# A change to a kernel

A Trainium2 kernel in raw Bass. Each change is traced through the code before it is run; then its result is given, and at the end why.

## The inputs

From the reference program:

~~~python
D_MODEL = 1024
BATCH = 1
SEQ = 256
DEPTH = 2
N_HEADS = 8
QK_NOPE_DIM = 128
QK_ROPE_DIM = 64
QK_DIM = QK_NOPE_DIM + QK_ROPE_DIM
V_HEAD_DIM = 128
Q_LORA_RANK = 384
KV_LORA_RANK = 256
ROPE_THETA = 10000.0
Q_BLOCK = 128
POOL_WINDOWS = (2, 4, 8, 16)
N_POOL_GROUPS = 4
POOL_GROUP_DIM = 128
POOL_DIM = N_POOL_GROUPS * POOL_GROUP_DIM
N_BRANCHES = 2
IN_DIM = POOL_DIM + Q_LORA_RANK + KV_LORA_RANK + QK_ROPE_DIM + N_BRANCHES * D_MODEL
SPLIT_POINTS = (POOL_DIM,
                POOL_DIM + Q_LORA_RANK,
                POOL_DIM + Q_LORA_RANK + KV_LORA_RANK,
                POOL_DIM + Q_LORA_RANK + KV_LORA_RANK + QK_ROPE_DIM)
D_FF = 2816
NORM_EPS = 1e-6
kernel_name = "macaron_gated_pool_mla_trunk"
_drawn_inputs = setup_inputs
def setup_inputs(seed: int = 0) -> dict:
    key = jax.random.key(seed)
    ks = jax.random.split(key, 24)
    f32 = jnp.float32
    def w(k, shape, fan_in):
        return jax.random.normal(k, shape, f32) * (fan_in ** -0.5)
    def gain(k, shape):
        return 1.0 + 0.02 * jax.random.normal(k, shape, f32)
    L, D = DEPTH, D_MODEL
    offsets = jax.random.randint(ks[1], (BATCH, 1), 0, 4096, dtype=jnp.int32)
    positions = offsets + jnp.arange(SEQ, dtype=jnp.int32)[None, :]
    return {
        "x": jax.random.normal(ks[0], (BATCH, SEQ, D), f32),
        "positions": positions,
        "norm_ffn1": gain(ks[2], (L, D)),
        "ffn1_up": w(ks[3], (L, D, 2 * D_FF), D),
        "ffn1_down": w(ks[4], (L, D_FF, D), D_FF),
        "norm_mix": gain(ks[5], (L, D)),
        "w_in": w(ks[6], (L, D, IN_DIM), D),
        "b_gate": 0.02 * jax.random.normal(ks[7], (L, N_BRANCHES * D), f32),
        "pool_maps": w(ks[8], (L, N_POOL_GROUPS, POOL_GROUP_DIM, POOL_GROUP_DIM), POOL_GROUP_DIM),
        "pool_scale": 1.0 + 0.1 * jax.random.normal(ks[9], (L, POOL_DIM), f32),
        "w_pool_proj": w(ks[10], (L, POOL_DIM, D), POOL_DIM),
        "q_latent_norm": gain(ks[11], (L, Q_LORA_RANK)),
        "w_uq": w(ks[12], (L, Q_LORA_RANK, N_HEADS * QK_DIM), Q_LORA_RANK),
        "kv_latent_norm": gain(ks[13], (L, KV_LORA_RANK)),
        "w_ukv": w(ks[14], (L, KV_LORA_RANK, N_HEADS * (QK_NOPE_DIM + V_HEAD_DIM)), KV_LORA_RANK),
        "w_attn_proj": w(ks[15], (L, N_HEADS * V_HEAD_DIM, D), N_HEADS * V_HEAD_DIM),
        "w_out": w(ks[16], (L, D, D), D),
        "norm_ffn2": gain(ks[17], (L, D)),
        "ffn2_up": w(ks[18], (L, D, 2 * D_FF), D),
        "ffn2_down": w(ks[19], (L, D_FF, D), D_FF),
        "final_norm": gain(ks[20], (D,)),
    }
def setup_inputs(seed=0):
    import zlib
    import numpy as np
    out = dict(_drawn_inputs(seed))
    spreads = {}
    factors = {'norm_ffn1': 4.667,
     'norm_mix': 4.07,
     'b_gate': 8.0,
     'q_latent_norm': 8.0,
     'kv_latent_norm': 8.0,
     'norm_ffn2': 5.67,
     'final_norm': 2.956}
    for name, (base, spread) in spreads.items():
        noise = np.random.default_rng([zlib.crc32(name.encode()), seed]).standard_normal(out[name].shape)
        drawn = base * np.exp(spread * noise) if base else spread * noise
        out[name] = __import__('jax').numpy.asarray(drawn.astype(out[name].dtype))
    for name, factor in factors.items():
        out[name] = (out[name] * factor).astype(out[name].dtype)
    return out
~~~

## The kernel

This version passes the check below. Parts that the changes do not touch are left out, as marked.

~~~python
import numpy as np
from contextlib import ExitStack
import concourse.bass as bass
from concourse import mybir
F32 = mybir.dt.float32
F32R = mybir.dt.float32r
I32 = mybir.dt.int32
ACT = mybir.ActivationFunctionType
ALU = mybir.AluOpType
AX = mybir.AxisListType
P = 128
S, D, DEPTH = 256, 1024, 2
TB = S // P
KD = D // P
HEADS, NOPE, ROPE, VD = 8, 128, 64, 128
QK = NOPE + ROPE
QR, KVR = 384, 256
# ... lines 18 to 36 left out
PAIRS = HEADS // 2
# ... lines 38 to 43 left out
M_PP = M_PAIR + 2 * PAIRS
# ... lines 45 to 62 left out
ROUND = 1.5 * 2.0 ** 23
TWO_PI = (6.28125, float(np.float32(0.0019350051879882812)), 3.0199159819344e-07)
PI_LOW = float(np.nextafter(np.float32(np.pi), np.float32(0)))
# ... lines 66 to 72 stand in the diff
GU_BANK, TR_BANK = 4, 6
NORM_T_BANK = ((6, 7), (0, 2))
MERGE_T_BANK = ((6, 7), (3, 1))
def shape_constants():
# ... lines 77 to 81 left out
    for g, w in enumerate(WINDOWS):
# ... lines 83 to 87 left out
    half = ROPE // 2
    freq = np.float32(THETA) ** (-np.arange(0, ROPE, 2, dtype=np.float32) / np.float32(ROPE))
    freq = freq.astype(np.float32)
    freq_f = np.tile(freq, 4)[:, None] * np.ones((1, QUAD), np.float32)
# ... lines 92 to 97 left out
class Event:
    def __init__(self, sem, per_layer, first=0):
        self.sem, self.per_layer, self.first = sem, per_layer, first
    def upto(self, layer, n):
        return layer * self.per_layer + (n + self.first)
def trunk(nc, x_in, positions, gains, ffn1_up, ffn1_down, w_in, b_gate, pool_maps, pool_scale,
          w_pool_proj, q_latent_norm, w_uq, kv_latent_norm, w_ukv, w_attn_proj, w_out,
          ffn2_up, ffn2_down, c_ident, c_causal, c_window, c_inv_count, c_rotary, out):
    with ExitStack() as ctx:
        def sb(name, shape, dt=F32):
            return ctx.enter_context(nc.sbuf_tensor(name, shape, dt))
        def sem(name):
            return ctx.enter_context(nc.semaphore(name))
        def event(name, per_layer, first=0):
            return Event(sem(name), per_layer, first)
        x = sb("x", [P, TB, D])
        xs = sb("xs", [P, TB, D])
        raw = sb("raw", [P, RING, GROUP])
        w_hi = sb("w_hi", [P, RING, GROUP], F32R)
        w_lo = sb("w_lo", [P, RING, GROUP], F32R)
        xT = sb("xT", [P, 2, KD, S], F32R)
        pair1 = sb("pair1", [P, 2, KD, S], F32R)
        small_T = sb("small_T", [P, 2, 4 * S], F32R)
        latT = sb("latT", [P, 2, 3 + 3, S], F32R)
        oT = sb("oT", [P, 2, HEADS, S], F32R)
        xp = sb("xp", [P, 2, PG * S], F32R)
        window = sb("window", [P, PG * (S + P)], F32R)
        gates = sb("gates", [P, TB, 2 * D])
        scores = sb("scores", [P, 2, 3 * S])
        ident = sb("ident", [P, P])
        causal = sb("causal", [P, 2 * P])
        inv_count = sb("inv_count", [P, PG, RAMP])
# ... lines 130 to 136 stand in the diff
        psum = ctx.enter_context(nc.psum_tensor("psum", [P, 8, N512], F32))
        silu_sb = scores[:, 0, 0:TB * CH].rearrange("p (t n) -> p t n", t=TB)
        act_sb = scores[:, 1, 0:TB * CH].rearrange("p (t n) -> p t n", t=TB)
        tmp = scores[:, :, :].rearrange("p a n -> p (a n)")[:, 0:PG * S]
        poolT = oT[:, :, 0:PG, :]
        tsum = xs[:, :, :].rearrange("p a n -> p (a n)")
# ... lines 143 to 147 left out
        qlat_s = xs[:, 0, 0:TB * QR].rearrange("p (t n) -> p t n", t=TB)
        kvlat_s = xs[:, 1, 0:TB * 3 * P].rearrange("p (t n) -> p t n", t=TB)
        rot_a = xs[:, 1, 3 * S:3 * S + TB * ROPE].rearrange("p (t n) -> p t n", t=TB)
        rot_b = xs[:, 1, 3 * S + TB * ROPE:3 * S + 2 * TB * ROPE].rearrange("p (t n) -> p t n", t=TB)
        qlT, kvT, krT = latT[:, :, 0:3, :], latT[:, :, 3:5, :], latT[:, :, 5, :]
        turn_t = turn[:, :, QUAD:].rearrange("p c (t n) -> p c t n", t=TB)
        def pair(p, part):
            if (p, part) == (2, VV):
                return oT[:, :, HEADS - 2:HEADS, :]
            buf = (xT, pair1)[p % 2]
            return buf[:, :, 2 * part:2 * part + 2, :]
        NSQ, NMS, NRS = 0, 2, 4
        LSQ, LMS, LRS = 6, 10, 14
# ... lines 161 to 186 left out
        w_hi_done = event("w_hi_done", GROUPS)
        w_lo_done = event("w_lo_done", GROUPS, RING)
        w_used = event("w_used", GROUPS, RING)
# ... lines 190 to 196 stand in the diff
        normed_late = [event(f"normed_late{t}", 3, 1) for t in range(TB)]
        norm_tr = event("norm_tr", 3 * QUARTERS, QUARTERS)
        norm_hi = event("norm_hi", 3 * QUARTERS, QUARTERS)
# ... lines 200 to 223 left out
        krot_step = event("krot_step", 4)
        lat_tr, lat_hi, lat_lo = event("lat_tr", 2 * TB), event("lat_hi", 2 * TB), event("lat_lo", 2 * TB)
        xp_hi, xp_lo = event("xp_hi", TB), event("xp_lo", TB)
        gate_done, gate_biased, gate_sig = event("gate_done", 4), event("gate_biased", 4 * TB), event("gate_sig", 4 * TB)
        pool_done, pool_scaled = event("pool_done", 1), event("pool_scaled", 2)
# ... lines 229 to 234 stand in the diff
        inv_done, prob_done = event("inv_done", PAIRS), event("prob_done", PAIRS)
        prob_tr, prob_hi, prob_lo = event("prob_tr", PAIRS), event("prob_hi", PAIRS), event("prob_lo", PAIRS)
        pv_done, o_hi, o_lo = event("pv_done", PAIRS), event("o_hi", PAIRS), event("o_lo", PAIRS)
# ... lines 238 to 242 left out
        def blk(t):
            return slice(t * P, (t + 1) * P)
        def flat(v, i):
            return v[:, i].rearrange("p a n -> p (a n)")
# ... lines 247 to 257 left out
        def half(h):
            return slice(h * N512, (h + 1) * N512)
        def part_count(p, part):
            return PART_ORDER.index((p, part)) + 1
# ... lines 262 to 287 left out
        def two(v):
            return v.rearrange("p (a n) -> p a n", a=2)
# ... lines 290 to 296 stand in the diff
            return psum[:, b:b + 2, :].rearrange("p b n -> p (b n)")
        def mix_source(m, L):
            def rows(w, a, k, c0, n):
                return w[L, a * P:(a + k) * P, c0:c0 + n].rearrange("(k p) n -> p k n", p=P)
            if m < M_KV:
                return rows(w_in, 4 * (m - M_Q), 4, C_Q, QR)
            if m < M_POOL:
                return rows(w_in, 4 * (m - M_KV), 4, C_KV, KVW)
            if m < M_G0:
                return rows(w_in, 4 * (m - M_POOL), 4, C_POOL, POOL)
            for c, m0 in enumerate((M_G0, M_G1, M_G2, M_G3)):
                if m0 <= m < m0 + 2:
                    return rows(w_in, 4 * (m - m0), 4, C_GATE + c * N512, N512)
            if m == M_MAPS:
                return pool_maps[L].rearrange("g c d -> c g d")
            if m < M_PP:
                p, kv = (m - M_PAIR) // 2, (m - M_PAIR) % 2
                return rows(w_ukv, 0, 2, p * N512, N512) if kv else rows(w_uq, 0, 3, p * 2 * QK, 2 * QK)
            if m < M_AP:
                return rows(w_pool_proj, 0, 4, (m - M_PP) * N512, N512)
# ... lines 317 to 338 left out
        def _(sp):
# ... lines 340 to 363 left out
            def ffn(L, f):
                q0 = f * FFN2_0 // RING
                if L == 0 and f == 0:
                    load_first(0)
                    for t in range(TB):
                        sp.dma_start(x[:, t, half(1)], x_in[0, blk(t), half(1)]).then_inc(x_landed[1][t], 16)
# ... lines 370 to 389 left out
            for t, h in ((0, 0), (0, 1), (1, 1)):
                sp.wait_ge(out_rows[h], t + 1)
                sp.dma_start(out_v[:, t, half(h)], xs[:, t, half(h)]).then_inc(out_landed, 16)
            sp.wait_ge(out_landed, 16 * TB * 2)
        @block.gpsimd
        def _(pool):
            def broadcast(dst, src, landed):
                return pool.dma_start(dst, src.to_broadcast(list(dst.shape))).then_inc(landed, 16)
# ... lines 398 to 400 left out
            def load_tables():
                pool.wait_ge(act_done.sem, act_done.upto(0, 4 * TB))
                pool.dma_start(freq, c_rotary).then_inc(pos_landed, 16)
                for i in range(4):
                    pool.dma_start(pos_f_i[i * HALF:(i + 1) * HALF, :],
                                   positions[0:1, i * QUAD:(i + 1) * QUAD].to_broadcast([HALF, QUAD])).then_inc(pos_landed, 16)
# ... lines 407 to 420 left out
            def rot_op(ins):
                step[0] += 1
                ins.then_inc(rot_step, 1)
                pool.wait_ge(rot_step, step[0])
# ... lines 425 to 431 left out
            def rotary_angles():
# ... lines 433 to 441 left out
                for unit in (1024.0, 1.0):
                    scalar(turns, angle, 1.0 / (2 * np.pi * unit), ALU.mult, ROUND, ALU.add)
                    scalar(turns, turns, -ROUND, ALU.add)
                    for c in TWO_PI:
                        scalar(product, turns, -c * unit, ALU.mult)
                        tensor(angle, product, angle, ALU.add)
                scalar(turn[:, 0, :], angle, QUARTER_TURN, ALU.add)
                scalar(turns, turn[:, 0, :], PI_LOW, ALU.is_gt, -2 * np.pi, ALU.mult)
                tensor(turn[:, 0, :], turn[:, 0, :], turns, ALU.add)
                scalar(turn[:, 0, :], turn[:, 0, :], PI_LOW, ALU.min, -PI_LOW, ALU.max)
                scalar(turn[:, 1, :], angle, PI_LOW, ALU.min, -PI_LOW, ALU.max)
                scalar(turn[:, 2, :], turn[:, 1, :], -1.0, ALU.mult)
                rot_op(pool.tensor_copy(window[:, :], window_f))
            def normalise(L, p):
                row, st = scores[:, p % 2, :], stat2[:, p % 2, :]
# ... lines 457 to 459 left out
                for cols, i, n in ((slice(0, 2 * S), 12, S), (slice(2 * S, 3 * S), 14, P)):
                    v = row[:, cols].rearrange("p (h n) -> p h n", h=2)
# ... lines 462 to 472 stand in the diff
                    pool.wait_ge(normed_late[t].sem, normed_late[t].upto(L, s))
                broadcast(gain[:, :], gains[bass.ds(L * 3 + s + 1, 1), :], gain_landed)
            pool.wait_ge(exponent_set, 2)
            def rest(L):
# ... lines 477 to 481 left out
                broadcast(lat_gain[:, QR:QR + KVR], kv_latent_norm[bass.ds(L, 1), :], latg_landed)
# ... lines 483 to 485 left out
                for i in range(2):
                    pool.wait_ge(lat_ms.sem, lat_ms.upto(L, i + 1))
                    rs = stat[:, LRS + 2 * i:LRS + 2 * i + 2]
# ... lines 489 to 494 stand in the diff
                normalise(L, 1)
                rope(L, 3)
                next_gain(L, 2)
                norm_rsqrt(L, 2)
            def last_rows():
                for t in range(TB):
                    pool.wait_ge(final_x, 2 * t + 1)
                    pool.tensor_tensor(xs[:, t, half(0)], x[:, t, half(0)], gain[:, half(0)],
                                       ALU.mult).then_inc(final_gained, 1)
# ... lines 504 to 516 left out
        def _(act):
# ... lines 518 to 524 left out
            def first_split(k):
                act.wait_ge(first_landed[1][k], 16)
                piece = slice(k * N512, (k + 1) * N512)
                act.activation(w_hi[:, 1, piece], raw[:, 1, piece],
                               ACT.Copy).then_inc(first_hi if k < 3 else w_hi_done.sem, 1)
            def first_norm(h, t):
# ... lines 531 to 534 left out
                act.activation(xT[:, 0, 4 * h:4 * h + 4, blk(t)], first_x(h, t), ACT.Copy).then_inc(norm_hi.sem, 1)
# ... lines 536 to 542 left out
            def begin():
                act.sem_inc(w_hi_done.sem, 1)
                act.wait_ge(gain_turned, 1)
                act.activation(gain_T, psum[:, 1, 0:KD], ACT.Copy).then_inc(gain_kept, 1)
# ... lines 547 to 565 left out
            def high(L, after, n, dst, src, done):
                act.wait_ge(after.sem, after.upto(L, n))
                act.activation(dst, src, ACT.Copy).then_inc(done.sem, 1)
# ... lines 569 to 604 left out
            def plainB(L, f, d):
# ... lines 606 to 609 left out
                act.activation(w_hi[:, 1, B21 * N512:], raw[:, 1, B21 * N512:], ACT.Copy).then_inc(plainB_hi.sem, 1)
            def sumB_half(L, f, d, i):
                cols = slice(2 * i * N512, 2 * (i + 1) * N512)
                act.wait_ge(sumB_step.sem, sumB_step.upto(L, (f * SEVEN + d) * 3 + (1, 3)[i]))
                act.activation(tsum_hi[:, cols], tsum[:, cols], ACT.Copy).then_inc(sumB_hi.sem, 1)
# ... lines 615 to 619 left out
            def ffn(L, f):
# ... lines 621 to 646 left out
                high(L, plainA_hi, f * (SEVEN + 1) + SEVEN + 1, m1, psum[:, 4, :], m1_copied)
# ... lines 648 to 654 left out
                    split(L + 1, 0, 0, None, 1)
                hidden(L, f, j)
            def operands(L, p, which):
# ... lines 658 to 664 stand in the diff
                    part_products(act, L, p, part)
# ... lines 666 to 675 stand in the diff
                st = stat2[:, p % 2, :]
                act.wait_ge(bias_done.sem, bias_done.upto(L, p + 1))
                for i, (cols, bank) in enumerate(zip(ROWS, (6, 6, 7, 7))):
                    n = cols.stop - cols.start
                    src = psum[:, bank, (i % 2) * n:(i % 2 + 1) * n]
                    last = act.activation(row[:, cols], src, ACT.Exp, scale=SCALE,
                                          bias=st[:, 4 + i:5 + i], accum_out=st[:, 8 + i:9 + i])
                last.then_inc(exp_done.sem, 1)
            def probs(L, p):
                high(L, prob_tr, p + 1, small_T[:, 0, 0:3 * S], banks(0)[:, 0:3 * S], prob_hi)
            def heads_out(L, p):
                high(L, pv_done, p + 1, flat(oT[:, :, 2 * p:2 * p + 2, :], 0), psum[:, 0, :], o_hi)
# ... lines 688 to 692 left out
            def latent_squares(L, i):
                done, m, bank, dst, n = ((q_done, M_Q, 4, qlat_s, QR), (kv_done, M_KV, 2, kvlat_s, KVR))[i]
# ... lines 695 to 700 left out
            def latent(L, i):
                for t in range(TB):
                    high(L, lat_tr, 2 * i + t + 1, latT[:, 0, 3 * i:3 * i + 3, blk(t)],
# ... lines 704 to 713 stand in the diff
                latent_squares(L, 0)
                split_mix(L, 4)
                split_mix(L, 5)
# ... lines 717 to 719 left out
                for t in range(TB):
                    products(act, L, xp_done, 0, t, MIX0 + M_POOL + 1)
                    act.activation(xpt[:, 0, t, :], psum[:, 6 + t, :], ACT.Copy, scale=rstd(t)).then_inc(xp_hi.sem, 1)
                split_mix(L, 8)
                if L == 0:
                    act.wait_ge(rot_step, ROT_STEPS)
                    act.activation(turn[:, :, :], turn[:, :, :], ACT.Sin).then_inc(rotary_ready, 1)
# ... lines 727 to 733 left out
                high(L, pool_scaled, 1, flat(poolT, 0), tmp, pool_hi)
# ... lines 735 to 799 left out
            for t in range(TB):
                act.dma_start(x[:, t, half(0)], x_in[0, blk(t), half(0)]).then_inc(x_landed[0][t], 16)
# ... lines 802 to 826 left out
            for t in range(TB):
# ... lines 828 to 835 left out
                act.activation(xs[:, t, half(0)], xs[:, t, half(0)], ACT.Copy, scale=rstd(t)).then_inc(out_rows[0], 1)
            act.wait_ge(out_rows[0], TB)
            act.dma_start(out_v[:, 1, half(0)], xs[:, 1, half(0)]).then_inc(out_landed, 16)
        @block.vector
        def _(dve):
            def mul_add(dst, a, c, b):
                return dve.scalar_tensor_tensor(out=dst, in0=a, scalar=c, in1=b, op0=ALU.mult, op1=ALU.add)
            def times(dst, a, b):
                return dve.tensor_tensor(dst, a, b, ALU.mult)
            def minus(dst, a, b):
                return dve.tensor_tensor(dst, a, b, ALU.subtract)
# ... lines 847 to 856 left out
            def low(L, high_done, n, dst, src, hi, done):
                dve.wait_ge(high_done.sem, high_done.upto(L, n))
                minus(dst, src, hi.bitcast(F32)).then_inc(done.sem, 1)
            def update(L, s, h, t):
                y_ready(dve, L, s, h, t)
                bank = 2 * t + h
                mul_add(x[:, t, half(h)], psum[:, bank, :], 1.0 if s == 2 else 0.5,
                        x[:, t, half(h)]).then_inc(x_ready.sem, 1)
                dve.wait_ge(x_ready.sem, x_ready.upto(L, quarter(s, h, t)))
                times(xs[:, t, half(h)], x[:, t, half(h)], gain[:, half(h)]).then_inc(normed_sem(h, t), 1)
            def normed_sem(h, t):
                return normed_late[t].sem if h else normed.sem
            def mean_squares(L, s):
                for t in range(TB):
                    dve.wait_ge(sq_done.sem, sq_done.upto(L, TB * s + t + 1))
                    dve.tensor_scalar(stat[:, NMS + t:NMS + t + 1], stat[:, NSQ + t:NSQ + t + 1], 1.0 / D, EPS,
                                      ALU.mult, ALU.add).then_inc(ms_done.sem, 1)
# ... lines 874 to 904 left out
            def first_gained(h, t):
                dve.wait_ge(norm_tr.sem, norm_tr.upto(0, quarter(0, h, t)))
                dve.tensor_tensor(first_x(h, t), tr_view(NORM_T_BANK[h][t]),
                                  gain_T[:, 4 * h:4 * h + 4].unsqueeze(2).to_broadcast([P, 4, P]),
                                  ALU.mult).then_inc(normed_sem(h, t), 1)
            def first_mean(h, t):
                c = LSQ + 2 * t + h
                part = stat[:, LMS + t:LMS + t + 1]
                if h:
                    dve.wait_ge(sq_done.sem, sq_done.upto(0, t + 1))
                    dve.wait_ge(first_part, t + 1)
                    mul_add(stat[:, NMS + t:NMS + t + 1], stat[:, c:c + 1], 1.0 / D, part).then_inc(ms_done.sem, 1)
                else:
                    dve.wait_ge(first_sq, t + 1)
                    dve.tensor_scalar(part, stat[:, c:c + 1], 1.0 / D, EPS, ALU.mult, ALU.add).then_inc(first_part, 1)
# ... lines 920 to 955 left out
            def last_rows():
                dve.wait_ge(gain_landed, DEPTH * 3 * 16)
                for t in range(TB):
                    for h in range(2):
# ... lines 960 to 964 left out
                        mul_add(x[:, t, half(h)], psum[:, 2 * t + h, :], 0.5, x[:, t, half(h)]).then_inc(final_x, 1)
# ... lines 966 to 970 left out
            def final_mean(t):
                c, part = LSQ + 2 * t, stat[:, LMS + t:LMS + t + 1]
                dve.wait_ge(final_sq, 2 * t + 1)
                dve.tensor_scalar(part, stat[:, c:c + 1], EPS, None, ALU.add).then_inc(final_part, 1)
                dve.wait_ge(final_sq, 2 * t + 2)
                dve.wait_ge(final_part, t + 1)
                dve.tensor_tensor(stat[:, NMS + t:NMS + t + 1], stat[:, c + 1:c + 2], part, ALU.add).then_inc(final_ms, 1)
            def final_scale(t):
                dve.wait_ge(final_rstd, t + 1)
                dve.scalar_tensor_tensor(out=xs[:, t, half(1)], in0=x[:, t, half(1)], scalar=rstd(t),
                                         in1=gain[:, half(1)], op0=ALU.mult, op1=ALU.mult).then_inc(out_rows[1], 1)
# ... lines 982 to 998 left out
            def hidden_rows(L, f, j, t):
                n = (f * NCH + j) * TB + t + 1
                dve.wait_ge(silu_done.sem, silu_done.upto(L, n))
                dve.scalar_tensor_tensor(out=act_sb[:, t, :], in0=psum[:, gu_bank(j, t), CH:2 * CH], scalar=rstd(t),
                                         in1=silu_sb[:, t, :], op0=ALU.mult, op1=ALU.mult).then_inc(act_done.sem, 1)
# ... lines 1004 to 1016 left out
            def addA(L, f, d):
# ... lines 1018 to 1023 left out
                minus(tile(S3), tile(A11), tile(A21)).then_inc(sumA_step.sem, 1)
                dve.wait_ge(sumA_step.sem, sumA_step.upto(L, n + 1))
                minus(tile(S2), tile(S1), tile(A11)).then_inc(sumA_step.sem, 1)
                dve.wait_ge(sumA_step.sem, sumA_step.upto(L, n + 2))
                minus(tile(S4), tile(A12), tile(S2)).then_inc(sumA_step.sem, 1)
# ... lines 1029 to 1031 left out
            def plainB(L, f, d):
# ... lines 1033 to 1035 left out
                minus(w_lo[:, 1, rest], raw[:, 1, rest], w_hi[:, 1, rest].bitcast(F32)).then_inc(plainB_lo.sem, 1)
# ... lines 1037 to 1043 left out
            def addB_second(L, f, d):
                n = (f * SEVEN + d) * 3
                dve.wait_ge(sumB_step.sem, sumB_step.upto(L, n + 1))
                minus(quad(tsum, T2), quad(raw[:, 1, :], B22), quad(tsum, T1)).then_inc(sumB_step.sem, 1)
                dve.wait_ge(sumB_step.sem, sumB_step.upto(L, n + 2))
                minus(quad(tsum, T4), quad(raw[:, 1, :], B21), quad(tsum, T2)).then_inc(sumB_step.sem, 1)
# ... lines 1050 to 1052 left out
            def sumB_half(L, f, d, i):
                cols = slice(2 * i * N512, 2 * (i + 1) * N512)
                dve.wait_ge(sumB_hi.sem, sumB_hi.upto(L, (f * SEVEN + d) * 2 + i + 1))
                minus(tsum_lo[:, cols], tsum[:, cols], tsum_hi[:, cols].bitcast(F32)).then_inc(sumB_lo.sem, 1)
# ... lines 1057 to 1062 left out
            def into_x(L, f, n, t, h, src, after):
                if after:
                    dve.wait_ge(joined.sem, joined.upto(L, 8 * f + after))
                mul_add(x[:, t, half(h)], src, 0.5, x[:, t, half(h)]).then_inc(joined.sem, 1)
            def join_first(L, f):
# ... lines 1068 to 1070 left out
                dve.tensor_tensor(u2, psum[:, 6, :], m1, ALU.add).then_inc(joined.sem, 1)
                dve.wait_ge(joined.sem, joined.upto(L, 8 * f + 2))
                dve.tensor_tensor(u3, psum[:, 7, :], u2, ALU.add).then_inc(joined.sem, 1)
# ... lines 1074 to 1129 left out
            def latent_norm(L, i):
# ... lines 1131 to 1133 left out
                for t in range(TB):
                    c = LRS + 2 * i + t
                    last = dve.scalar_tensor_tensor(out=dst[:, t, 0:n], in0=psum[:, bank + t, 0:n],
                                                    scalar=stat[:, c:c + 1], in1=lat_gain[:, g0:g0 + n],
                                                    op0=ALU.mult, op1=ALU.mult)
                last.then_inc(lat_normed.sem, 1)
            def latent_mean_squares(L, i):
                n = (QR, KVR)[i]
                dve.wait_ge(lat_sq.sem, lat_sq.upto(L, 2 * i + 2))
                dve.tensor_scalar(stat[:, LMS + 2 * i:LMS + 2 * i + 2], stat[:, LSQ + 2 * i:LSQ + 2 * i + 2],
                                  1.0 / n, EPS, ALU.mult, ALU.add).then_inc(lat_ms.sem, 1)
            def rotate_key(L):
                h = ROPE // 2
                k = kvlat_s[:, :, KVR:KVR + ROPE]
                for t in range(TB):
                    last = dve.tensor_scalar(k[:, t, :], psum[:, 2 + t, KVR:KVR + ROPE], rstd(t), None, ALU.mult)
                last.then_inc(krot_step.sem, 1)
                dve.wait_ge(krot_step.sem, krot_step.upto(L, 1))
                dve.wait_ge(rotary_ready, 1)
                for i in range(2):
                    times(rot_a[:, :, i * h:(i + 1) * h], k[:, :, i * h:(i + 1) * h], turn_t[:, 0, :, :])
                times(rot_b[:, :, 0:h], k[:, :, h:], turn_t[:, 2, :, :])
# ... lines 1156 to 1166 stand in the diff
                        psum[:, (4, 2)[i] + t, 0:3 * P].rearrange("p (k n) -> p k n", k=3),
                        latT[:, 0, 3 * i:3 * i + 3, blk(t)], lat_lo)
            def pool_scale_rows(L, i):
                products(dve, L, pool_done, 0, i, MIX0 + M_MAPS)
                src = banks(6)
                if i == 0:
                    sums, means = (v.rearrange("p (g n) -> p g n", g=PG) for v in (src, tmp))
                    times(means[:, :, 0:RAMP], sums[:, :, 0:RAMP], inv_count[:, :, :])
                    last = times(means[:, :, RAMP:], sums[:, :, RAMP:],
                                 inv_count[:, :, RAMP - 1:RAMP].to_broadcast([P, PG, S - RAMP]))
                else:
                    scale = pscale[:, bass.ds(L, 1), :].rearrange("p l g -> p (l g)")
                    last = dve.tensor_tensor(tmp.rearrange("p (g n) -> p g n", g=PG),
                                             src.rearrange("p (g n) -> p g n", g=PG),
                                             scale.unsqueeze(2).to_broadcast([P, PG, S]), ALU.mult)
                last.then_inc(pool_scaled.sem, 1)
            def pool_low(L, i):
                dst = (poolT, mixT)[i]
                low(L, pool_hi, i + 1, flat(dst, 1), tmp, flat(dst, 0), pool_lo)
            def operands(L, p, which):
# ... lines 1187 to 1194 stand in the diff
                dve.reciprocal(st[:, 12:16], st[:, 8:12]).then_inc(inv_done.sem, 1)
                dve.wait_ge(inv_done.sem, inv_done.upto(L, p + 1))
                for i, cols in enumerate(ROWS):
                    last = dve.tensor_scalar(row[:, cols], row[:, cols], st[:, 12 + i:13 + i], None, ALU.mult)
                last.then_inc(prob_done.sem, 1)
            def maxima(L, p):
# ... lines 1201 to 1204 left out
                for i, (bank, n) in enumerate(((6, S), (6, S), (7, P), (7, P))):
                    src = psum[:, bank, (i % 2) * n:(i % 2 + 1) * n]
                    last = dve.tensor_tensor_reduce(src, src, causal[:, 2 * P - n:], 1.0, LOWEST, ALU.add, ALU.max,
# ... lines 1208 to 1210 left out
                dve.tensor_scalar(st[:, 4:8], st[:, 0:4], -SCALE, None, ALU.mult).then_inc(bias_done.sem, 1)
            def probs(L, p):
                low(L, prob_hi, p + 1, small_T[:, 1, 0:3 * S], banks(0)[:, 0:3 * S], small_T[:, 0, 0:3 * S], prob_lo)
# ... lines 1214 to 1216 left out
            def gate_a(L, n):
                for t in range(TB):
                    g = gates[:, t, n * N512:(n + 1) * N512]
                    products(dve, L, a_done, n, t, MIX0 + M_PP + n)
                    times(g, g, psum[:, 2 + 2 * n + t, :]).then_inc(a_gated.sem, 1)
            def gate_b(L, n):
                for t in range(TB):
# ... lines 1224 to 1228 left out
                    dve.tensor_tensor(xs[:, t, cols], xs[:, t, cols], gates[:, t, cols], ALU.add).then_inc(merged.sem, 1)
# ... lines 1230 to 1232 left out
            def mixer(L):
# ... lines 1234 to 1243 left out
                for t in range(TB):
                    dve.wait_ge(xp_hi.sem, xp_hi.upto(L, t + 1))
                    dve.scalar_tensor_tensor(out=xpt[:, 1, t, :], in0=psum[:, 6 + t, :], scalar=rstd(t),
                                             in1=xpt[:, 0, t, :].bitcast(F32), op0=ALU.mult,
# ... lines 1248 to 1265 left out
                split_mix(L, 15)
                split_mix(L, 16)
# ... lines 1268 to 1284 stand in the diff
                maxima(L, 1)
# ... lines 1286 to 1292 stand in the diff
                operands(L, 3, (QRO,))
                scale(L, 2)
                heads_out(L, 1)
                operands(L, 3, (VV,))
# ... lines 1297 to 1331 left out
        def _(pe):
            def passes(dst, a_hi, a_lo, b_hi, b_lo, first, last):
                nc.tensor.matmul(dst, a_hi, b_hi, start=first, stop=False)
                nc.tensor.matmul(dst, a_hi, b_lo, start=False, stop=False)
                return nc.tensor.matmul(dst, a_lo, b_hi, start=False, stop=last)
            def wait(ev, L, n):
                pe.wait_ge(ev.sem, ev.upto(L, n))
# ... lines 1339 to 1358 left out
            def project(w, width, bank, a, stat_T, halves, done=None, before=None, piece=None):
                hi, lo = w
                for t in range(TB):
                    if before is not None:
                        before(t)
                    for k in range(4):
# ... lines 1365 to 1367 left out
                        last = passes(psum[:, bank[t], 0:width], stat_T[:, 0, 4 * a + k, blk(t)],
                                      stat_T[:, 1, 4 * a + k, blk(t)], hi[:, cols], lo[:, cols],
                                      first=(a == 0 and k == 0), last=(a == halves - 1 and k == 3))
# ... lines 1371 to 1429 left out
            def seven(d, which):
                for a, kind, b, bank in which:
                    hi, lo = ((w_hi[:, 1, :], w_lo[:, 1, :]), (tsum_hi, tsum_lo))[kind]
                    tile = slice(a * P, (a + 1) * P)
                    last = passes(psum[:, bank, :], small_T[:, 0, tile], small_T[:, 1, tile], quad(hi, b), quad(lo, b),
                                  first=(isinstance(d, int) and d == 0),
# ... lines 1436 to 1449 left out
            def ffn(L, f):
# ... lines 1451 to 1516 left out
                else:
                    down(L, f, q0 + NCH - 1, 2, NCH - 1, turn_next)
                    turn_norm(L, 2 * f + 1, 0, 1)
# ... lines 1520 to 1525 stand in the diff
                hi, lo = mix_weights(L, M_PAIR + 2 * p)
                for part, tile0, count in ((QN, 0, 2), (QRO, 2, 1)):
                    free(L, p, part)
                    for i in range(count):
                        for k in range(3):
                            cols = slice(k * QW + (tile0 + i) * P, k * QW + (tile0 + i + 1) * P)
                            last = passes(psum[:, 2 + part, i * S:(i + 1) * S], hi[:, cols], lo[:, cols],
                                          qlT[:, 0, k, :], qlT[:, 1, k, :], first=(k == 0), last=(k == 2))
                    if part == QN:
                        last.then_inc(part_done.sem, 1)
                last.then_inc(w_used.sem, 1)
            def pair_keys(L, p):
                hi, lo = mix_weights(L, M_PAIR + 2 * p + 1)
                free(L, p, KN)
                for i in range(2):
                    for k in range(2):
                        cols = slice(k * N512 + i * 2 * P, k * N512 + i * 2 * P + P)
                        last = passes(psum[:, 2 + KN, i * S:(i + 1) * S], hi[:, cols], lo[:, cols],
                                      kvT[:, 0, k, :], kvT[:, 1, k, :], first=(k == 0), last=(k == 1))
# ... lines 1545 to 1548 left out
                for t in range(TB):
                    for k in range(2):
                        last = passes(psum[:, 2 + VV, t * S:(t + 1) * S].rearrange("p (h n) -> p h n", h=2),
                                      kvT[:, 0, k, blk(t)], kvT[:, 1, k, blk(t)],
                                      values(hi, k), values(lo, k), first=(k == 0), last=(k == 1))
                last.then_inc(w_used.sem, 1)
            def pair_scores(L, p):
                wait(part_lo, L, part_count(p, QRO))
# ... lines 1557 to 1560 left out
                q, qr, k = pair(p, QN), pair(p, QRO), pair(p, KN)
                for t, bank, n in ((1, 6, S), (0, 7, P)):
                    for i in range(2):
# ... lines 1564 to 1571 stand in the diff
                if p:
                    wait(o_lo, L, p)
                row = scores[:, p % 2, :]
                for i in range(2):
                    for dst, src in ((psum[:, 0, i * S:i * S + P], 2 * S + i * P),
                                     (psum[:, 0, i * S + P:(i + 1) * S], i * S),
                                     (psum[:, 1, i * P:(i + 1) * P], i * S + P)):
                        last = nc.tensor.transpose(dst, row[:, src:src + P], ident[:, :])
                last.then_inc(prob_tr.sem, 1)
            def pair_values(L, p):
                wait(prob_lo, L, p + 1)
                wait(part_lo, L, part_count(p, VV))
                v = pair(p, VV)
                for i in range(2):
                    c = slice(i * P, (i + 1) * P)
                    passes(psum[:, 0, i * S:(i + 1) * S], v[:, 0, 0, c], v[:, 1, 0, c],
                           small_T[:, 0, i * S:(i + 1) * S], small_T[:, 1, i * S:(i + 1) * S], first=True, last=False)
                    late = slice(2 * S + i * P, 2 * S + (i + 1) * P)
                    last = passes(psum[:, 0, i * S + P:(i + 1) * S], v[:, 0, 1, c], v[:, 1, 1, c],
                                  small_T[:, 0, late], small_T[:, 1, late], first=False, last=True)
                last.then_inc(pv_done.sem, 1)
            def latent(L, i):
                bank, src = ((4, qlat_s), (2, kvlat_s))[i]
                wait(lat_normed, L, i + 1)
                if i:
                    wait(krot_step, L, 4)
# ... lines 1598 to 1624 left out
            def mixer(L):
# ... lines 1626 to 1634 left out
                pe.wait_ge(rotary_ready, 1)
# ... lines 1636 to 1651 left out
                pair_values(L, 0)
                pair_keys(L, 3)
                turn_probs(L, 1)
                pair_scores(L, 2)
# ... lines 1656 to 1661 stand in the diff
                pair_scores(L, 3)
                w = mix_weights(L, M_PP + 1)
                wait(part_lo, L, part_count(3, VV))
# ... lines 1665 to 1675 left out
                wait(o_lo, L, PAIRS)
# ... lines 1677 to 1711 left out
def kernel(**inputs):
# ... lines 1713 to 1716 left out
    rows = [inputs[name][layer] for layer in range(DEPTH) for name in ("norm_ffn1", "norm_mix", "norm_ffn2")]
# ... lines 1718 to 1726 left out
~~~

## The check

Each version is built for the chip and then run in the instruction-level simulator with its race detector on. The run must end, and the outputs must be finite and agree with the reference within bounds. A version can fail by a data race, a semaphore race, a deadlock, NaN or inf, wrong values, a read of memory that it has not written, or a refusal by the build. The simulator fills memory that was never written with NaN and refuses most reads of bytes that still belong to an earlier tile. The race detector takes semaphore waits and drains, with what follows from them, as order. Queue order serves between TensorE's matmuls and transposes, except in the row-tile case below; on another engine it does not order a compute instruction's write after an earlier compute instruction's read, whatever the distance. It also counts as data races, when nothing orders them, two engines on one PSUM bank and 32-partition quadrant, reads included; two matmuls from different row tiles of one tiling mode into one bank and quadrant; and two Pool instructions in which different Q7 cores both read or both write the same 16 partitions, the cores being counted from each operand's start partition. A wait on an engine's compute instruction covers its earlier compute instructions. Most reads of SBUF or PSUM bytes last written under another tensor's name are refused, padding included.

## Change 1, to the kernel above

~~~diff
--- before.py
+++ after.py
@@ -66,7 +66,7 @@
 QUAD = S // 4
 HALF = ROPE // 2
 ROT_STEPS = 4 + TB + 2 * 8 + 7
-TURN_ROWS = (0, 0, 1, 2)
+TURN_ROWS = ((0, 0), (2, 1))
 QN, QRO, KN, VV = range(4)
 PART_ORDER = [(p, part) for p in range(2) for part in (QN, KN, VV, QRO)]
 PART_ORDER += [(2, QN), (2, KN), (2, VV), (2, QRO), (3, QN), (3, KN), (3, QRO), (3, VV)]
@@ -130,7 +130,7 @@
         gain = sb("gain", [P, D])
         lat_gain = sb("lat_gain", [P, QR + KVR])
         hid_sums = sb("hid_sums", [P, 2, S])[:, :, :]
-        rot_f = sb("rot_f", [P, S])
+        rot_f = sb("rot_f", [P, 2, S])
         turn = sb("turn", [P, 3, 2 * QUAD])
         pscale = sb("pscale", [P, DEPTH, PG])
         stat = sb("stat", [P, 32])
@@ -190,7 +190,7 @@
         seen_set = sem("seen_set")
         exponent_set, pos_landed = sem("exponent_set"), sem("pos_landed")
         out_rows = [sem(f"out_rows{h}") for h in range(2)]
-        rot_step, rotary_ready = sem("rot_step"), sem("rotary_ready")
+        rot_step, rotary_ready, turns_doubled = sem("rot_step"), sem("rotary_ready"), sem("turns_doubled")
         QUARTERS = 2 * TB
         x_ready = event("x_ready", 3 * QUARTERS, QUARTERS)
         normed = event("normed", 3 * TB, TB)
@@ -229,6 +229,7 @@
         pool_hi, pool_lo = event("pool_hi", 2), event("pool_lo", 2)
         part_done = event("part_done", 2 * PAIRS)
         rope_in, rope_done = event("rope_in", PAIRS), event("rope_done", PAIRS)
+        rope_cos, rope_sin = event("rope_cos", PAIRS), event("rope_sin", PAIRS)
         part_hi, part_lo = event("part_hi", 4 * PAIRS), event("part_lo", 4 * PAIRS)
         score_done = event("score_done", PAIRS)
         max_done, bias_done, exp_done = event("max_done", PAIRS), event("bias_done", PAIRS), event("exp_done", PAIRS)
@@ -290,7 +291,11 @@
         def gu_group(f, j):
             return f * FFN2_0 + (1 if isinstance(j, int) and j == 0 else 3 * j)
         def rope_rows(p):
-            return xs[:, p % 2, half(1)]
+            rows = xs[:, p % 2, half(1)]
+            return rows[:, 0:S], rows[:, S:2 * S]
+        def stacked(p, i, low):
+            h = i ^ low
+            return pair(p, QRO)[h * ROPE:(h + 1) * ROPE, 0, i, :]
         def part_products(eng, L, p, part):
             products(eng, L, part_done, 2 * p + part // 2, part % 2, MIX0 + M_PAIR + 2 * p + part // 2)
         def banks(b):
@@ -462,11 +467,16 @@
                     last = pool.tensor_tensor(v, v, st[:, i:i + 2].unsqueeze(2).to_broadcast([P, 2, n]), ALU.mult)
                 last.then_inc(prob_done.sem, 1)
             def rope(L, p):
-                both = rope_rows(p).rearrange("p (h n) -> p h n", h=2)
+                q, swapped = rope_rows(p)
                 pool.wait_ge(rope_in.sem, rope_in.upto(L, p + 1))
+                pool.wait_ge(turns_doubled, 16)
+                pool.tensor_tensor(swapped, swapped, rot_f[:, 1, :], ALU.mult).then_inc(rope_sin.sem, 1)
+                pool.wait_ge(rope_cos.sem, rope_cos.upto(L, p + 1))
+                pool.wait_ge(rope_sin.sem, rope_sin.upto(L, p + 1))
+                pool.tensor_tensor(q, q, swapped, ALU.add).then_inc(rope_done.sem, 1)
+            def double_turns():
                 pool.wait_ge(rotary_ready, 2)
-                pool.tensor_tensor(both, both, rot_f[:, :].unsqueeze(1).to_broadcast([P, 2, S]),
-                                   ALU.mult).then_inc(rope_done.sem, 1)
+                pool.dma_start(rot_f[ROPE:P], rot_f[0:ROPE]).then_inc(turns_doubled, 16)
             def next_gain(L, s):
                 pool.wait_ge(normed.sem, normed.upto(L, normed_count(s, TB - 1)))
                 for t in range(TB):
@@ -489,6 +499,8 @@
                     rsqrt(rs, stat[:, LMS + 2 * i:LMS + 2 * i + 2], 2, lat_rstd.sem)
                     pool.wait_ge(lat_rstd.sem, lat_rstd.upto(L, i + 1))
                     pool.tensor_tensor(rs, rs, stat[:, NRS:NRS + TB], ALU.mult).then_inc(lat_scale.sem, 1)
+                if L == 0:
+                    double_turns()
                 rope(L, 0)
                 rope(L, 1)
                 rope(L, 2)
@@ -658,7 +670,10 @@
                 for part in which:
                     src = psum[:, 2 + part, :]
                     if part == QRO:
-                        high(L, rope_done, p + 1, flat(pair(p, part), 0), rope_rows(p), part_hi)
+                        act.wait_ge(rope_done.sem, rope_done.upto(L, p + 1))
+                        for i in range(2):
+                            last = act.activation(stacked(p, i, 0), rope_rows(p)[0][i * ROPE:(i + 1) * ROPE], ACT.Copy)
+                        last.then_inc(part_hi.sem, 1)
                         continue
                     if part == VV and p == 3:
                         act.wait_ge(pv_done.sem, pv_done.upto(L, p - 1))
@@ -666,10 +681,9 @@
                     act.activation(flat(pair(p, part), 0), src, ACT.Copy).then_inc(part_hi.sem, 1)
             def rope_copy(L, p):
                 part_products(act, L, p, QRO)
-                for i in range(2):
-                    for r in range(2):
-                        last = act.activation(rope_rows(p)[r * ROPE:(r + 1) * ROPE, i * S:(i + 1) * S],
-                                              psum[i * ROPE:(i + 1) * ROPE, 2 + QRO, 0:S], ACT.Copy)
+                for i in range(4):
+                    last = act.activation(rope_rows(p)[1][i * HALF:(i + 1) * HALF],
+                                          psum[(i ^ 1) * HALF:((i ^ 1) + 1) * HALF, 2 + QRO, 0:S], ACT.Copy)
                 last.then_inc(rope_in.sem, 1)
             def softmax(L, p):
                 row = scores[:, p % 2, :]
@@ -704,10 +718,11 @@
                          psum[:, (4, 2)[i] + t, 0:3 * P].rearrange("p (k n) -> p k n", k=3), lat_hi)
             def spread_turns():
                 act.wait_ge(rotary_ready, 1)
-                for c, row in enumerate(TURN_ROWS):
-                    for i in range(4):
-                        last = act.activation(rot_f[c * HALF:(c + 1) * HALF, i * QUAD:(i + 1) * QUAD],
-                                              turn[i * HALF:(i + 1) * HALF, row, 0:QUAD], ACT.Copy)
+                for c, rows in enumerate(TURN_ROWS):
+                    for b, row in enumerate(rows):
+                        for i in range(4):
+                            last = act.activation(rot_f[b * HALF:(b + 1) * HALF, c, i * QUAD:(i + 1) * QUAD],
+                                                  turn[i * HALF:(i + 1) * HALF, row, 0:QUAD], ACT.Copy)
                 last.then_inc(rotary_ready, 1)
             def mixer(L):
                 split_mix(L, 3)
@@ -1156,11 +1171,8 @@
                 times(rot_b[:, :, h:], k[:, :, 0:h], turn_t[:, 1, :, :]).then_inc(krot_step.sem, 1)
                 dve.wait_ge(krot_step.sem, krot_step.upto(L, 2))
                 dve.tensor_tensor(k, rot_a, rot_b, ALU.add).then_inc(krot_step.sem, 1)
-                for i in range(2):
-                    c = KVR + ROPE + i * h
-                    last = dve.tensor_tensor(kvlat_s[:, :, c:c + h], rot_a[:, :, (1 - i) * h:(2 - i) * h],
-                                             rot_b[:, :, (1 - i) * h:(2 - i) * h], ALU.add)
-                last.then_inc(krot_step.sem, 1)
+                dve.tensor_tensor(kvlat_s[:, :, KVR + ROPE:KVR + 2 * ROPE], rot_a, rot_b,
+                                  ALU.add).then_inc(krot_step.sem, 1)
             def latent(L, i):
                 for t in range(TB):
                     low(L, lat_hi, 2 * i + t + 1, latT[:, 1, 3 * i:3 * i + 3, blk(t)],
@@ -1187,8 +1199,18 @@
                 for part in which:
                     src = psum[:, 2 + part, :]
                     if part == QRO:
-                        src = rope_rows(p)
+                        dve.wait_ge(part_hi.sem, part_hi.upto(L, part_count(p, part)))
+                        for i in range(2):
+                            last = minus(stacked(p, i, 1), rope_rows(p)[0][i * ROPE:(i + 1) * ROPE],
+                                         stacked(p, i, 0).bitcast(F32))
+                        last.then_inc(part_lo.sem, 1)
+                        continue
                     low(L, part_hi, part_count(p, part), flat(pair(p, part), 1), src, flat(pair(p, part), 0), part_lo)
+            def rope_cosine(L, p):
+                part_products(dve, L, p, QRO)
+                if L == 0 and p == 0:
+                    dve.wait_ge(turns_doubled, 16)
+                times(rope_rows(p)[0], psum[:, 2 + QRO, 0:S], rot_f[:, 0, :]).then_inc(rope_cos.sem, 1)
             def scale(L, p):
                 row, st = scores[:, p % 2, :], stat2[:, p % 2, :]
                 dve.wait_ge(exp_done.sem, exp_done.upto(L, p + 1))
@@ -1268,17 +1290,20 @@
                 gate(L, 3)
                 split_mix(L, 17)
                 operands(L, 0, (QN,))
+                rope_cosine(L, 0)
                 split_mix(L, 18)
                 operands(L, 0, (KN, VV))
                 split_mix(L, 19)
                 operands(L, 0, (QRO,))
                 operands(L, 1, (QN,))
+                rope_cosine(L, 1)
                 split_mix(L, 20)
                 maxima(L, 0)
                 operands(L, 1, (KN, VV, QRO))
                 scale(L, 0)
                 split_mix(L, 21)
                 operands(L, 2, (QN,))
+                rope_cosine(L, 2)
                 split_mix(L, 22)
                 operands(L, 2, (KN, VV))
                 probs(L, 0)
@@ -1286,7 +1311,9 @@
                 split_mix(L, 23)
                 operands(L, 2, (QRO,))
                 heads_out(L, 0)
-                operands(L, 3, (QN, KN))
+                operands(L, 3, (QN,))
+                rope_cosine(L, 3)
+                operands(L, 3, (KN,))
                 split_mix(L, 24)
                 probs(L, 1)
                 maxima(L, 2)
@@ -1520,6 +1547,7 @@
             def free(L, p, part):
                 if p and part == QRO:
                     wait(rope_in, L, p)
+                    wait(rope_cos, L, p)
                 elif p:
                     wait(part_lo, L, part_count(p - 1, part))
             def pair_queries(L, p):
@@ -1564,8 +1592,8 @@
                         dst = psum[:, bank, i * n:(i + 1) * n]
                         passes(dst, q[:, 0, i, blk(t)], q[:, 1, i, blk(t)], k[:, 0, i, 0:n], k[:, 1, i, 0:n],
                                first=True, last=False)
-                        last = passes(dst, qr[:, 0, i, blk(t)], qr[:, 1, i, blk(t)], krT[:, 0, 0:n], krT[:, 1, 0:n],
-                                      first=False, last=True)
+                        for c in range(2):
+                            last = nc.tensor.matmul(dst, qr[:, 0, i, blk(t)], krT[:, c, 0:n], start=False, stop=(c == 1))
                 last.then_inc(score_done.sem, 1)
             def turn_probs(L, p):
                 wait(prob_done, L, p + 1)
@@ -1656,6 +1684,7 @@
                 w = mix_weights(L, M_PP)
                 wait(part_lo, L, part_count(3, QN))
                 wait(rope_in, L, PAIRS)
+                wait(rope_cos, L, PAIRS)
                 wait(pool_lo, L, 2)
                 project(w, N512, (2, 3), 0, mixT, 1, a_done, before=lambda t: pair_values(L, 1) if t else None)
                 turn_probs(L, 2)
~~~

### Trace

1. Hunks in order.
- `TURN_ROWS` becomes `((0, 0), (2, 1))`.
- `rot_f` grows to `[P, 2, S]`, 1 KiB more per partition.
- New semaphore `turns_doubled`; new events `rope_cos`, `rope_sin`.
- `rope_rows(p)` returns two 256-column halves of `xs[:, p % 2, half(1)]`; `stacked` names 64-partition blocks of the hi plane of `pair(p, QRO)`.
- Pool `rope`: multiply, then add, with new waits. `double_turns` copies `rot_f[0:64]` to `rot_f[64:128]` by DMA, in layer 0 only.
- Act `operands` QRO: two `stacked` copies. `rope_copy` writes a half-swapped copy from bank 3. `spread_turns` fills partitions 0-63.
- DVE `rotate_key` duplicates the rotated key. DVE `operands` QRO: two `minus`. New `rope_cosine` reads bank 3, with four calls.
- PE: `free` and the later `project` wait on `rope_cos`; `pair_scores` uses two matmuls in place of `passes`.

2. Tables. Since `turn[:, 0]` holds the angle plus a quarter turn, rows 0, 1, 2 become cos, sin, -sin after `ACT.Sin`. With `HALF` = 32, `spread_turns` writes c=0: cos on partitions 0-31 and 32-63; c=1: -sin on 0-31, sin on 32-63. Every block starts at 0, 32, 64 or 96 and spans 32. `double_turns` waits `rotary_ready` >= 2, the increment of the last copy, and fills 64-127. Pool waits `turns_doubled` >= 16 in each `rope`; DVE waits at L=0, p=0, ahead of all later reads on its queue. One DMA increments this semaphore, once. Both planes are written before the first read.

3. Rotation values. Bank `2 + QRO` = 3, columns 0:256, holds head 0 on partitions 0-63 and head 1 on 64-127. `rope_copy` for i=0..3 takes source blocks 1, 0, 3, 2, so `swapped` = [q2, q1] per head. The sum is q1·cos − q2·sin on the first 32 rows and q2·cos + q1·sin on the next 32. The key has `rot_b[:, :, 0:h]` = k2·(−sin) and `rot_b[:, :, h:]` = k1·sin, the same convention. The new key write covers columns 320:384 of the 384-wide `kvlat_s`, so `krT` holds the rotated key twice, and `krot_step` still counts 4.

4. Score products. `stacked(p, 0, 0)` is partitions 0-63 of slot 0, `stacked(p, 0, 1)` is 64-127; for i=1, hi sits at 64-127 and lo at 0-63. Each slot is thus filled on all 128 partitions. Contracting against `krT[:, 0]` and `krT[:, 1]` gives (hi+lo)·(k_hi+k_lo). `start=False` adds onto the group that `passes(..., first=True)` opened just before. The values are right if ordering holds.

5. Operands of the new `minus`. For i=0 both inputs start at partition 0 and the output at 64; for i=1 both inputs start at 64 and the output at 0. The Trainium skill, "VectorE: DVE Perf Modes", states that the back end refuses SBUF inputs with different start partitions; these agree. Whether the builder accepts a 64-partition output shifted by 64 is not shown in the printed lines. DVE reads hi after `part_hi` and writes the other partitions of the slot; PE waits `part_lo` before reading.

6. Pool neighbours. The multiply writes `swapped` after `rope_in`; the add waits both `rope_cos` and `rope_sin` at p+1. All operands start at partition 0 with 128 partitions, so each core keeps its own 16. Next trip: `rope(L, p+1)` multiplies on the other `xs` slot; its reads of `rot_f` come from the same cores. Pool order is closed by `rope_sin`.

7. Bank 3 now has two readers. Before the change only Act read the QRO products there. Now:
- Act: `part_products(act, L, p, QRO)`, then four copies out of `psum[.., 2 + QRO, 0:S]`, source quadrants 1, 0, 3, 2.
- DVE: `part_products(dve, L, p, QRO)`, then `times(rope_rows(p)[0], psum[:, 2 + QRO, 0:S], ...)` over all four quadrants.

Does anything order the two? `rope_cosine` waits on the PE products and, once, on `turns_doubled`. It has no wait on `rope_in`; `rope_copy` has no wait on `rope_cos`.

8. Indirect order, p=0, L=0. Just before, DVE runs `operands(L, 0, (QN,))`, whose `low` waits `part_hi` >= `part_count(0, QN)` = 1, the Act copy from bank 2. That covers Act instructions up to that copy. `turns_doubled` carries Pool's waits, among them `lat_rstd`, and `rotary_ready` >= 2 from `spread_turns`, none of them from `rope_copy`. The call sites of `rope_copy` in the Act `mixer` are left out. Two placements exist:
- After the QN copy: DVE's wait does not cover it. The reverse order needs Act to wait, directly or through another engine, on the DVE increment of `rope_cosine(L, 0)` or a later one. `rope_copy` itself only waits on PE products, issued before either read; the printed `split_mix` calls on both engines have bodies left out.
- Before the QN copy: `part_hi` = 1 would cover it and close the suspicion.

PE writes QN first with its own `part_done` increment, QRO second on `w_used`, and `part % 2` selects 0 for QN and 1 for QRO. That early QN signal serves a consumer which takes QN first. The printed lines give no wait between the two readers.

9. Middle and last trips. For p=1, `rope_cosine(L, 1)` follows `part_hi` >= `part_count(1, QN)` = 5; for p=2, 9; for p=3, 13. Each names the QN copy of the same pair. The QRO counts 4, 8, 12, 15 do follow `rope_copy` of their pair through `rope_done`, but the one DVE has passed belongs to pair p−1. In layer 1 the `turns_doubled` wait is absent as well. The Trainium skill, "PSUM — Partial Sum Buffer", reports that a ScalarE read with a VectorE read on one bank and quadrant raises a collision, and the check counts it as a data race. The gap recurs on eight trips.

10. Reuse of bank 3 by PE. `free(L, p, QRO)` waits `rope_in` >= p and `rope_cos` >= p; `project` into banks (2, 3) waits both at `PAIRS` = 4. Both readers are finished before the overwrite.

11. Reuse of `xs`. `rope_cosine(L, 2)` overwrites slot 0's `q`. Its earlier readers are DVE's `minus` of pair 0, followed by `part_lo` count 4, which PE waits in `pair_scores(L, 0)`; DVE's `maxima(L, 0)` follows those scores, its wait lines left out. `rope_copy(L, 2)` overwrites `swapped`, last read by Pool's add, which Act awaited through `rope_done` >= 1. No fault shows here.

12. Cycles. Pool's `rope(L, 0)` waits `rope_cos` 1; DVE's `rope_cosine` waits `turns_doubled`, which Pool issues before `rope`. PE's new waits name increments that depend only on earlier PE work. No cycle appears, and each new event gets 4 increments per layer from a single engine.

13. Weighing. Arithmetic, first writes and counts hold. A build refusal over the shifted `minus` output would come first but rests on nothing printed. The standing fault is the pair of reads of bank 3 by Act's `rope_copy` and DVE's `rope_cosine`, with no printed wait between them; only an unseen placement of `rope_copy` ahead of the QN copy, or a wait in left-out lines, would order them. The forecast is a data race, a PSUM bank conflict, at pair 0 of layer 0.

Verdict before the run: it fails with a data race (chance of passing: 22 in 100).

### Result

The version failed with a data race.

~~~text
PsumBankConflict: PSUM bank conflict (core 0): DVE READ(psum) and the earlier Activation READ(psum) both use PSUM bank 3, partitions 0-31, and nothing orders them: the earlier instruction is Activation instruction #195 and engine DVE is only synchronized with Activation instructions through #192.
Prior Instruction I-1113 : ACT Activation out=[dt.float32@xs_set+66304:[[2048, 32], [1, 256]]] in=[dt.float32@psum_set+1536:[[4096, 32], [1, 256]], 0, 1, 0] func=ActivationFunctionType.Copy 
Current Instruction I-2353 : DVE TensorTensor wait:S[turns_doubled]>=16 out=[dt.float32@xs_set+512:[[2048, 128], [1, 256]]] in=[dt.float32@psum_set+1536:[[4096, 128], [1, 256]], dt.float32@rot_f_set:[[512, 128], [1, 256]]] op=AluOpType.mult  update:S[rope_cos]++1
~~~

## Trying a fix

Steps 7 to 9 found this fault. I-1113, Activation #195, is `rope_copy`'s trip i=1, since 66304 = 32·2048 + 768; I-2353 is `rope_cosine`. DVE's knowledge ends at #192. Bank 3 needs a wait for all four copies: `rope_in` at p+1, on every trip.

~~~diff
--- before.py
+++ after.py
@@ -1209,4 +1209,5 @@
             def rope_cosine(L, p):
                 part_products(dve, L, p, QRO)
+                dve.wait_ge(rope_in.sem, rope_in.upto(L, p + 1))
                 if L == 0 and p == 0:
                     dve.wait_ge(turns_doubled, 16)
~~~

The last of the four copies increments `rope_in`, so its count p+1 puts all Activation reads of bank 3 before the DVE read, in both layers. No count or space changes. The risk is a deadlock if a left-out Activation line before `rope_copy` waits for a later DVE step, such as `maxima`; a copy right after that pair's QN operand is likely and avoids this. Steps 10 and 11 argue against a second fault. Chance of passing: 84 in 100.

The patched version passed the check.

The pass confirms that the `rope_in` wait orders the two readers and closes no cycle; it is the simulator's, the patched version was not run on a chip. For pair 0 of layer 0 the message puts `rope_copy` after the QN copy, as forecast, since DVE's `part_hi` wait covers Act up to that copy. Its exact place, and its place on the other trips, stay a guess at left-out lines, on which the try's case against a deadlock also rested. The patch cures the fault and gives up an overlap of two reads that may not overlap. The `part_products` wait before it, and PE's `rope_in` waits beside `rope_cos`, are now implied; no other place needs mending.

## Why change 1 failed

The rule comes from the check and from the Trainium skill, "PSUM — Partial Sum Buffer": the accesses of two engines to one bank and 32-partition quadrant must be ordered, reads included. That page reports an error status and mostly wrong data for colliding readers, so on a chip the run could end in error with wrong values whenever the reads overlap. In the kernel before the change Act alone read these products, and Pool took its rows from `xs` after `rope_in`.

The trace in hindsight. Step 7 decided it, and step 9 extended it to the later trips. Step 8 rested on the left-out call sites of `rope_copy` and left two placements open; for the first trip the message closes the question, since no wait of DVE covered the copy. For the other seven trips the race was never shown; the patched wait stands in the helper and orders all eight. Step 11 rested on the left-out waits of `maxima`, and its list of readers is short: Pool's add and Act's `stacked` copies also read `q`, but DVE awaited both through `part_hi` count 4. Step 12 says too much with "only": in layer 0 `rope_cos` also depends on `turns_doubled`, and so on the tables that Act and Pool make; its finding of no cycle held. The doubt of step 5 is settled: the build accepted the shifted `minus` output, and the patched version keeps it.

To carry over. When a change lets a second engine read or write a PSUM bank and 32-partition quadrant, check that waits or drains, with what follows from them, order it against the other engine's reads and writes there; a wait by each of two readers on the producing matmul orders neither against the other.
